# A change to a kernel

A Trainium2 kernel in raw Bass. Each change is traced through the code before it is run; then its result is given, and at the end why.

## The inputs

From the reference program:

~~~python
D_MODEL = 2048
BATCH = 1
SEQ = 512
DEPTH = 1
HEAD_DIM = 128
MIX_WIDTH = D_MODEL
N_RET_HEADS = MIX_WIDTH // HEAD_DIM // 2
N_DIFF_HEADS = MIX_WIDTH // HEAD_DIM // 2
RET_DK = HEAD_DIM
RET_DV = HEAD_DIM
RET_WIDTH = N_RET_HEADS * RET_DV
DIFF_DQK = HEAD_DIM // 2
DIFF_DV = HEAD_DIM
DIFF_WIDTH = N_DIFF_HEADS * DIFF_DV
D_FF = 4 * D_MODEL
RET_CHUNK = 128
Q_BLOCK = 128
ROPE_THETA = 500000.0
RET_THETA = 10000.0
DIFF_ROT_DIM = DIFF_DQK // 4
NORM_EPS = 1e-6
GN_EPS = 1e-5
IN_SPLITS = (RET_WIDTH, RET_WIDTH, RET_WIDTH, RET_WIDTH,
             N_DIFF_HEADS * 2 * DIFF_DQK, N_DIFF_HEADS * 2 * DIFF_DQK, DIFF_WIDTH)
IN_WIDTH = sum(IN_SPLITS)
kernel_name = "hybrid_retention_diffattn_block"
_drawn_inputs = setup_inputs
def setup_inputs(seed: int = 0) -> dict:
    key = jax.random.key(seed)
    ks = jax.random.split(key, 18)
    f32 = jnp.float32
    x = jax.random.normal(ks[0], (BATCH, SEQ, D_MODEL), f32)
    c = jax.random.normal(ks[1], (BATCH, D_MODEL), f32)
    w_ada = jax.random.normal(ks[2], (DEPTH, D_MODEL, 6 * D_MODEL), f32) * (0.5 * D_MODEL ** -0.5)
    b_ada = jax.random.normal(ks[3], (DEPTH, 6 * D_MODEL), f32) * 0.02
    norm1_w = 1.0 + 0.05 * jax.random.normal(ks[4], (DEPTH, D_MODEL), f32)
    norm2_w = 1.0 + 0.05 * jax.random.normal(ks[5], (DEPTH, D_MODEL), f32)
    w_in = jax.random.normal(ks[6], (DEPTH, D_MODEL, IN_WIDTH), f32) * D_MODEL ** -0.5
    ret_gn_w = 1.0 + 0.05 * jax.random.normal(ks[7], (DEPTH, RET_WIDTH), f32)
    diff_lq1 = 0.1 * jax.random.normal(ks[8], (DEPTH, DIFF_DQK), f32)
    diff_lk1 = 0.1 * jax.random.normal(ks[9], (DEPTH, DIFF_DQK), f32)
    diff_lq2 = 0.1 * jax.random.normal(ks[10], (DEPTH, DIFF_DQK), f32)
    diff_lk2 = 0.1 * jax.random.normal(ks[11], (DEPTH, DIFF_DQK), f32)
    diff_subln_w = 1.0 + 0.05 * jax.random.normal(ks[12], (DEPTH, DIFF_WIDTH), f32)
    w_out = jax.random.normal(ks[13], (DEPTH, MIX_WIDTH, D_MODEL), f32) * MIX_WIDTH ** -0.5
    w_mlp1 = jax.random.normal(ks[14], (DEPTH, D_MODEL, D_FF), f32) * D_MODEL ** -0.5
    w_mlp2 = jax.random.normal(ks[15], (DEPTH, D_FF, D_MODEL), f32) * D_FF ** -0.5
    final_norm_w = 1.0 + 0.05 * jax.random.normal(ks[16], (D_MODEL,), f32)
    return {"x": x, "c": c, "w_ada": w_ada, "b_ada": b_ada, "norm1_w": norm1_w,
            "norm2_w": norm2_w, "w_in": w_in, "ret_gn_w": ret_gn_w,
            "diff_lq1": diff_lq1, "diff_lk1": diff_lk1, "diff_lq2": diff_lq2,
            "diff_lk2": diff_lk2, "diff_subln_w": diff_subln_w, "w_out": w_out,
            "w_mlp1": w_mlp1, "w_mlp2": w_mlp2, "final_norm_w": final_norm_w}
def setup_inputs(seed=0):
    import zlib
    import numpy as np
    out = dict(_drawn_inputs(seed))
    spreads = {}
    factors = {'norm1_w': 3.733,
     'ret_gn_w': 8.0,
     'diff_lq1': 5.977,
     'diff_lk1': 64.0,
     'diff_lq2': 64.0,
     'diff_subln_w': 32.2,
     'norm2_w': 8.0,
     'diff_lk2': 8.0}
    for name, (base, spread) in spreads.items():
        noise = np.random.default_rng([zlib.crc32(name.encode()), seed]).standard_normal(out[name].shape)
        drawn = base * np.exp(spread * noise) if base else spread * noise
        out[name] = __import__('jax').numpy.asarray(drawn.astype(out[name].dtype))
    for name, factor in factors.items():
        out[name] = (out[name] * factor).astype(out[name].dtype)
    return out
~~~

## The kernel

This version passes the check below. Parts that the changes do not touch are left out, as marked.

~~~python
from contextlib import ExitStack
import numpy as np
import concourse.bass as bass
from concourse import mybir
F32 = mybir.dt.float32
F32R = mybir.dt.float32r
BF16 = mybir.dt.bfloat16
ALU = mybir.AluOpType
ACT = mybir.ActivationFunctionType
AX_X = mybir.AxisListType.X
P128 = 128
D = 2048
TOK = 512
# ... lines 14 to 20 left out
HALF = D // 2
# ... lines 22 to 31 left out
BLOCKS = 8
CHUNK = BLOCKS * P128
NRAW = 4
# ... lines 35 to 37 left out
MLP_GROUPS = FF // P128 // BLOCKS
# ... lines 39 to 65 left out
def ada_phase(h):
    if not isinstance(h, int):
# ... lines 68 to 82 left out
STRIP = [0, 512, 896, 1152]
STRIPS = 1280
ROWS = [0, 128, 384, 768]
V_B1, V_B, V_N1, V_N2, V_FIN, V_HEAD = 0, 32, 96, 112, 128, 144
N_VEC = 160
FORMS = (1, 2, 6, 5, 7, 3, 4)
MADE_FORMS = (5, 6, 3, 7, 1, 2, 4)
N_FORMS = len(FORMS)
FOLDED = MLP_GROUPS - 1
UNITS = 2 * FOLDED
STEPS = 2 * N_FORMS
N_STEPS = STEPS * UNITS
C_UP_END = C_MLP + 2 * BLOCKS * MLP_GROUPS
LAST_STAGES = ((("form", 5),), (("form", 6),), (("form", 3),), (("form", 7), ("piece", 0)), (("form", 1),),
               (("form", 2), ("piece", 1)), (("form", 4),), (("piece", 2),), (("piece", 3),))
STAGED_LAST = [stage for tile in LAST_STAGES for stage in tile]
LAST0 = N_FORMS * (FOLDED - 1)
N_STAGED = LAST0 + len(STAGED_LAST)
PAIR_OF = ((0, 1), (2, 2), (0, 1), (3, 3), (0, 1), (3, 3), (0, 1))
# ... lines 102 to 110 stand in the diff
def form_stage(g, form):
    if isinstance(g, int) and g == FOLDED - 1:
        return LAST0 + STAGED_LAST.index(("form", form))
    return N_FORMS * g + MADE_FORMS.index(form)
def piece_stage(q):
    return LAST0 + STAGED_LAST.index(("piece", q))
def down_row(g, m):
    return PER_GROUP * g + (C_MLP + 2 * BLOCKS + m)
def last_stages(tt):
    before = sum(len(stages) for stages in LAST_STAGES[:tt])
    return [(LAST0 + before + i, (LAST0 + before + i) % 2, kind, form) for i, (kind, form) in enumerate(LAST_STAGES[tt])]
def landed_after(r):
    s = next(Count(C_UP_END + j) for j in range(NRAW) if Count(C_UP_END + j).place(NRAW) == r)
    return 16 * s.value(NRAW, 1)
def wd_slot(n):
    return (2, 3, 1, 0)[n % 4]
class Count:
    def __init__(self, base, *terms):
        self.base, self.terms = base, terms
    def __add__(self, n):
        return Count(self.base + n, *self.terms)
    def value(self, per=1, add=0):
        total = self.base // per + add
# ... lines 134 to 148 left out
def made(s):
    if s.above(FIRST):
        return s.value(1, 1 - len(WHOLE))
    return SPLIT.index(s.base) + 1
def w_place(s):
    return (s + (KT - len(WHOLE))).place(NW) if s.above(FIRST) else SPLIT.index(s.base) % NW
def w_before(s):
# ... lines 156 to 158 left out
    i = chunks.index(s.base) - NW
    return chunks[i] + 1 if i >= 0 else None
def block_kernel(nc, x_t, c, ada, weights, vecs, lams, rot, decay, ident_in, mask_in, out):
    with ExitStack() as ctx:
        def sb(name, shape, dt=F32):
            return ctx.enter_context(nc.sbuf_tensor(name, shape, dt))
        def sem(name):
            return ctx.enter_context(nc.semaphore(name))
# ... lines 167 to 169 left out
        raw = sb("raw", [P128, NRAW, CHUNK])
        w_hi = sb("w_hi", [P128, NW, CHUNK], F32R)
        w_lo = sb("w_lo", [P128, NW, CHUNK], F32R)
# ... lines 173 to 202 left out
        pair, row = [P128, 2, TOK], [P128, TOK]
        sq, sq_head, ve = in_turn([("sq", pair, F32)], [("sq_head", row, F32), ("ve", row, F32)])
        hf, o_sb, sq_hi = in_turn([("hf", pair, F32)], [("o_sb", row, F32), ("sq_hi", row, F32R)])
        rot_a, rot_b = sb("rot_a", row), sb("rot_b", row)
        ones = rot_a[:, 0:P128]
        ssq, rs0 = in_turn([("ssq", row, F32)], [("rs0", row, F32)])
        r_all, rs1 = in_turn([("r_all", row, F32)], [("rs1", row, F32)])
        sq_lo = sb("sq_lo", row, F32R)
# ... lines 211 to 254 left out
        A_RAW, A_ACT_HI, A_ACT_LO, A_XY, A_SQ, A_ROT, A_TOP, KIB = 17408, 50176, 82944, 115712, 150528, 158720, 168960, 1024
# ... lines 256 to 260 left out
        quarters = [at("quarter_a1", [P128, 4, BLOCKS, P128], A_XY), at("quarter_a2", [P128, 4, BLOCKS, P128], A_RAW),
                    at("quarter_b1", [P128, 4, BLOCKS, P128], A_TOP + 16 * KIB),
                    at("quarter_b2", [P128, 4, BLOCKS, P128], A_TOP + 32 * KIB)]
        both = at("both", [P128, 4, 4, P128], A_TOP + 48 * KIB)
        wd_hi2 = at("wd_hi2", [P128, 2, CHUNK], A_TOP, F32R)
        wd_lo2 = at("wd_lo2", [P128, 2, CHUNK], A_TOP + 8 * KIB, F32R)
# ... lines 267 to 277 left out
        staged_kept = nc.dram_tensor("staged_kept", (N_STAGED, P128, 2048), F32, kind="Internal").ap()
# ... lines 279 to 285 left out
        def form_weights(j, form, kp):
            first, second = quarters[2 * j], quarters[2 * j + 1]
            low, high = slice(2 * kp, 2 * kp + 2), slice(4 + 2 * kp, 6 + 2 * kp)
            return {1: first[:, :, low], 2: first[:, :, high], 6: first[:, :, low], 5: both[:, :, low],
                    7: second[:, :, low], 3: second[:, :, high], 4: first[:, :, high]}[form]
# ... lines 291 to 298 left out
        raw_landed = [sem(f"raw_landed{i}") for i in range(NRAW)]
# ... lines 300 to 323 left out
        newton, half_ready, turned = sem("newton"), sem("half_ready"), sem("turned")
        first_ln, first_exp, first_newton = sem("first_ln"), sem("first_exp"), sem("first_newton")
        rotated_hi, rotated = sem("rotated_hi"), sem("rotated")
        wide_read = sem("wide_read")
        sq_lo_ready = sem("sq_lo_ready")
        y_part_ready, y_dif_ready, root_gated = sem("y_part_ready"), sem("y_dif_ready"), sem("root_gated")
        top_ready, ntop_ready, prob_ready = sem("top_ready"), sem("ntop_ready"), sem("prob_ready")
        top2_ready, ntop2_ready, prob2_ready = sem("top2_ready"), sem("ntop2_ready"), sem("prob2_ready")
        rtotal_ready, r_first_ready = sem("rtotal_ready"), sem("r_first_ready")
        second_ready, diff_ready, diff_turned = sem("second_ready"), sem("diff_ready"), sem("diff_turned")
        bank_free = [sem(f"bank_free{i}") for i in range(4)]
        relu_ready, usq_ready = sem("relu_ready"), sem("usq_ready")
        tile_half_done, x_last_ready = sem("tile_half_done"), sem("x_last_ready")
        hf_half_ready, act_hi_half_ready, act_half_ready = sem("hf_half_ready"), sem("act_hi_half_ready"), sem("act_half_ready")
        x_saved = sem("x_saved")
        sum_made, part_hi_ready, part_ready = sem("sum_made"), sem("part_hi_ready"), sem("part_ready")
        part_saved = [sem(f"part_saved{i}") for i in range(2)]
        quarter_landed = [sem(f"quarter_landed{i}") for i in range(4)]
        form_landed = [sem(f"form_landed{i}") for i in range(N_FORMS)]
# ... lines 343 to 348 stand in the diff
        last_gated, last_whole, y_meant, y_weighted = sem("last_gated"), sem("last_whole"), sem("y_meant"), sem("y_weighted")
        scaled_v, scaled_s = sem("scaled_v"), sem("scaled_s")
        out_written = sem("out_written")
        block = ctx.enter_context(nc.Block())
        @block.sync
        def _(sp):
            def load_raw(s):
                r = s.place(NRAW)
                before = s + -NRAW
                if not s.terms and before.base in WHOLE:
                    sp.wait_ge(chunk_done, before.base + 1)
                elif s.above(NRAW):
                    sp.wait_ge(lo_ready, made(before))
                sp.dma_start(raw[:, r], weights[s.value()]).then_inc(raw_landed[r], 16)
            def load_ada(a):
                r = ada_place(a)[0]
                ring = NADA if a.above(A_RET) else NADA_1
                if a.above(ring):
                    sp.wait_ge(dot_done, a.value(1, 1 - ring))
# ... lines 368 to 376 left out
            def load_phase(h, s0, slots):
                part = 0
                for j in range(len(slots)):
# ... lines 380 to 383 left out
                    if j == 2 and (not isinstance(h, int) or h < NRET):
# ... lines 385 to 388 left out
            for k in range(KT):
                for a in (2 * k, 2 * k + 1):
                    if a in HALF_ROWS:
                        load_ada_halves(HALF_ROWS.index(a))
# ... lines 393 to 404 left out
            with sp.Fori(EARLY + 1, NRET) as h:
# ... lines 406 to 410 left out
            with sp.Fori(0, 10) as i:
# ... lines 412 to 423 left out
            def load_up(s, row):
                r = s.place(NRAW)
                sp.wait_ge(lo_ready, made(s + -NRAW))
                sp.dma_start(raw[:, r], weights[row]).then_inc(raw_landed[r], 16)
            def load_quarter(q, row):
                sp.dma_start(quarters[q][:].rearrange("p m k c -> p m (k c)"),
                             weights[bass.ds(row, 4)].rearrange("m p c -> p m c")).then_inc(quarter_landed[q], 16)
            def load_form(pos, stage):
                sp.dma_start(form_sb[pos][:].rearrange("p k e t -> p (k e t)").bitcast(F32), staged_kept[stage])\
                    .then_inc(form_landed[pos], 16)
            def load_piece(q):
                sp.dma_start(piece_sb[q][:].rearrange("p k e t -> p (k e t)").bitcast(F32), staged_kept[piece_stage(q)])\
                    .then_inc(piece_landed[q], 16)
            def load_x_piece(i):
                part, d = i // 4, i % 4
                if i >= 2:
                    sp.wait_ge(x_turned, i - 1)
                sp.dma_start(x_piece[:, i % 2], x_kept[4 * d:4 * d + 4, :, half_tokens(part)].rearrange("k p t -> p k t"))\
                    .then_inc(x_piece_landed[i % 2], 16)
            def next_unit(v, q, row1, row2):
                sp.wait_ge(dlo_ready, STEPS * v - 2)
# ... lines 445 to 454 stand in the diff
                for j in range(16):
                    load_up(Count(C_MLP + j, (16, g)), PER_GROUP * g + (C_MLP + j))
            sp.wait_ge(x_saved, 16)
            load_quarter(0, down_row(0, 0))
            sp.wait_ge(part_saved[0], 16 * 4)
            sp.wait_ge(part_saved[1], 16 * 3)
            for pos in range(3):
# ... lines 462 to 467 stand in the diff
                sp.wait_ge(lo_ready, made(s + -NRAW))
                sp.dma_start(quarters[1][:, r].rearrange("p k c -> p (k c)"), weights[down_row(0, 8 + r)])\
                    .then_inc(raw_landed[r], 16)
            sp.wait_ge(chunk_done, C_UP_END)
            for pos in range(3, N_FORMS):
                load_form(pos, form_stage(0, FORMS[pos]))
            for i in range(2):
# ... lines 475 to 488 stand in the diff
            for q in range(4):
                sp.wait_ge(d_done, STEPS * (UNITS - 1) + 2 * q + 2)
                load_piece(q)
            sp.wait_ge(d_done, STEPS * (UNITS - 1) + 10)
            load_x_piece(0)
            load_x_piece(1)
            sp.wait_ge(dlo_ready, N_STEPS)
            for i in (2, 3):
                load_quarter(i, down_row(FOLDED, 4 * i))
            for i in range(4, 8):
                sp.wait_ge(dlo_ready, N_STEPS + 4 * (i - 3))
                load_quarter(i % 4, down_row(FOLDED, 4 * (i % 4)))
                load_x_piece(i - 2)
            load_x_piece(6)
            load_x_piece(7)
            def store(tb, cols, scaled, count):
                sp.wait_ge(scaled, count)
                sp.dma_start(out[tb * P128:(tb + 1) * P128, cols], y_acc[:, tb, cols]).then_inc(out_written, 16)
# ... lines 507 to 518 left out
        def _(pe):
# ... lines 520 to 539 left out
            def first_chunk(k):
# ... lines 541 to 549 left out
                pe.wait_ge(act_ready, SPLIT.index(k) + 1)
# ... lines 551 to 578 left out
            def whole_chunk(k):
                pe.wait_ge(raw_landed[k % NRAW], 16 * (k // NRAW + 1))
                pe.wait_ge(h_ready, WHOLE.index(k) + 1)
                for i in range(BLOCKS):
                    mm = pe.matmul(bank[i][:], raw[:, k % NRAW, i * P128:(i + 1) * P128], xy[:, k],
# ... lines 584 to 658 left out
            def ret_scores(hp):
                pe.wait_ge(q_ready, hp + 1)
                pe.wait_ge(k_ready, hp + 1)
                if not isinstance(hp, int) or hp > 0:
# ... lines 663 to 716 left out
            def first_tile_chunk(s, half):
                def low_half(k):
                    return (act_ready, len(SPLIT) + RESTS.index(k) + 1) if k in WHOLE else None
# ... lines 720 to 722 left out
            def project(h, s0, slots, stage):
                head1 = isinstance(h, int) and h == 1
                for j in range(slots):
                    at = j - 1 if head1 else j
                    late = stage is ret_stage and (at == 0 or at == 4 and not head1)
                    if at in stage and not late:
                        stage[at](h - 1)
# ... lines 730 to 735 left out
                    if late:
                        if head1 and at == 0:
                            pe.wait_ge(gate_ready, 1 + EARLY)
                        stage[at](h - 1)
# ... lines 740 to 752 left out
            with pe.Fori(EARLY + 1, NRET) as h:
# ... lines 754 to 756 left out
            with pe.Fori(0, 3) as i:
# ... lines 758 to 786 left out
            def form_chunk(v, j, pos, kp):
                i = 2 * pos + kp
                n, place = STEPS * v + i, STEPS * j + i
                pair = PAIR_OF[pos][j]
                pe.wait_ge(dhi_ready, n + 1)
                high, low = wd(True, place), wd(False, place)
                for kk in range(2):
                    cols = slice(kk * TOK, (kk + 1) * TOK)
                    for t in range(2):
                        tokens = slice(t * P128, (t + 1) * P128)
                        start = pos in STARTS and kp == 0 and kk == 0
                        pe.matmul(bank[2 * pair + t][:], form_sb[pos][:, 2 * kp + kk, 0, tokens], high[:, cols],
                                  start=start, stop=False, skip_group_check=True)
                        pe.matmul(bank[2 * pair + t][:], form_sb[pos][:, 2 * kp + kk, 1, tokens], high[:, cols],
                                  start=False, stop=False, skip_group_check=True)
                pe.wait_ge(dlo_ready, n + 1)
                for kk in range(2):
                    cols = slice(kk * TOK, (kk + 1) * TOK)
                    for t in range(2):
                        tokens = slice(t * P128, (t + 1) * P128)
                        mm = pe.matmul(bank[2 * pair + t][:], form_sb[pos][:, 2 * kp + kk, 0, tokens], low[:, cols],
                                       start=False, stop=kp == 1 and kk == 1, skip_group_check=True)
                mm.then_inc(d_done, 1)
            def unit(g, j):
                v = 2 * g + j
                for pos in range(N_FORMS):
                    if j == 0:
                        pe.wait_ge(form_landed[pos], 16 * g + 16)
                    if not isinstance(v, int) or N_FORMS * v + TAKEN_BEFORE[pos] > 0:
                        pe.wait_ge(p_taken, N_FORMS * v + TAKEN_BEFORE[pos])
                    if isinstance(v, int) and v < 2 and pos == 0:
                        pe.wait_ge(relu_ready, BLOCKS * MLP_GROUPS - 2 + 2 * v)
                    for kp in range(2):
                        form_chunk(v, j, pos, kp)
# ... lines 821 to 832 left out
            with pe.Fori(1, MLP_GROUPS) as g:
                with pe.Fori(0, 2) as q:
# ... lines 835 to 838 left out
            with pe.Fori(1, FOLDED) as g:
                for j in range(2):
                    unit(g, j)
            def last_product(i, kps):
# ... lines 843 to 845 left out
                for kp in kps:
# ... lines 847 to 859 left out
                    pe.wait_ge(dlo_ready, n + 1)
# ... lines 861 to 908 left out
        def _(act):
            def round_w(s):
                r, w = s.place(NRAW), w_place(s)
                act.wait_ge(raw_landed[r], 16 * s.value(NRAW, 1))
# ... lines 913 to 952 left out
            def take_gate(h, source, done, count):
                act.wait_ge(done, count)
                to = xy[:, NRET + h] if isinstance(h, int) else xy[:, bass.ds(h + NRET, 1)].squeeze(1)
                nc.scalar.activation(to, source[:], ACT.Silu).then_inc(gate_ready, 1)
            def take_v(h, s_end):
                act.wait_ge(chunk_done, s_end.value())
                if not isinstance(h, int) or h > 0:
# ... lines 960 to 974 left out
            def take_o(hp):
# ... lines 976 to 978 left out
                if not isinstance(hp, int) or hp >= 1:
# ... lines 980 to 1018 left out
            def head(h, s0, slots, stage):
                for j in range(slots):
                    head1 = isinstance(h, int) and h == 1
# ... lines 1022 to 1026 left out
                    if at in stage:
                        stage[at](h - 1)
                    if j == 5 and stage is ret_stage:
# ... lines 1030 to 1068 left out
            act.wait_ge(act_ready, len(SPLIT) + RESTS.index(11) + 1)
# ... lines 1070 to 1079 left out
            with act.Fori(EARLY + 1, NRET) as h:
# ... lines 1081 to 1085 left out
            with act.Fori(0, 3) as i:
# ... lines 1087 to 1134 left out
            def take_u(m, t, s_end, spare=None):
                act.wait_ge(chunk_done, s_end.value())
                if not isinstance(m, int) or m >= 2:
                    act.wait_ge(usq_ready, m - 1)
                nc.scalar.activation(relu[:, t % 2], bank[t if spare is None else spare][:], ACT.Relu).then_inc(relu_ready, 1)
            def stage_hi(stage, slot, kind, form, g, par):
                if not isinstance(stage, int) or stage >= 2:
                    act.wait_ge(part_saved[slot], (stage - slot) // 2 * 16 if isinstance(stage, int) else 8 * (stage - slot))
                if kind == "piece":
                    act.wait_ge(usq_ready, BLOCKS * FOLDED + 2 * form + 2)
                    nc.scalar.activation(staged_pieces[:, slot, :, 0], up_sb[1][:, 2 * form:2 * form + 2], ACT.Copy)\
                        .then_inc(part_hi_ready, 1)
                elif form in (1, 2, 4):
                    act.wait_ge(usq_ready, 8 * g + 8)
                    nc.scalar.activation(staged[:, slot, :, 0], up_block(par, form), ACT.Copy).then_inc(part_hi_ready, 1)
                else:
                    n = MADE_FORMS.index(form)
                    act.wait_ge(sum_made, 4 * g + n + 1)
                    nc.scalar.activation(staged[:, slot, :, 0], sums[:, n % 2], ACT.Copy).then_inc(part_hi_ready, 1)
            def d_hi(v, j, i):
                pos, kp = i // 2, i % 2
                n, form, g_of = STEPS * v + i, FORMS[pos], j
                first = isinstance(v, int) and v == 0
                if first and i < 2:
                    act.wait_ge(part_ready, LAST0 + STAGED_LAST.index(("form", 4)) + 1)
                elif first and i < 4:
                    act.wait_ge(chunk_done, C_UP_END)
                else:
                    act.wait_ge(d_done, n - 3)
                if form in (1, 2):
# ... lines 1165 to 1172 stand in the diff
                    for r in range(NRAW):
                        act.wait_ge(raw_landed[r], landed_after(r))
                else:
                    act.wait_ge(quarter_landed[1], 8 * v)
            def up_tile(g, tt, s, stages, par):
                for half in range(2):
                    round_w(s + (half + 1))
                take_u(8 * g + tt, tt % 4, s + 2)
                for stage, slot, kind, form in stages:
                    stage_hi(stage, slot, kind, form, g - 1, par)
            for t in range(4):
                if t == 2:
                    round_w(Count(C_MLP + 9))
                take_u(t, t, Count(C_MLP + 8))
            for t in range(4):
                for half in range(2):
                    if not (t == 0 and half == 0):
                        round_w(Count(C_MLP + 8 + 2 * t + half + 1))
                take_u(4 + t, t, Count(C_MLP + 8 + 2 * t + 2), SPARE_UP if t == 0 else None)
            with act.Fori(0, 3) as i:
# ... lines 1193 to 1197 left out
            for tt in range(7):
                up_tile(FOLDED, tt, Count(C_MLP + 16 * FOLDED + 2 * tt), last_stages(tt), 0)
# ... lines 1200 to 1202 left out
            take_u(8 * FOLDED + 7, 3, Count(C_UP_END))
            for tt in (7, 8):
                d_hi(0, 0, tt - 5)
                for stage, slot, kind, form in last_stages(tt):
                    stage_hi(stage, slot, kind, form, FOLDED - 1, 0)
            for i in range(4, STEPS):
                d_hi(0, 0, i)
            for i in range(STEPS):
                d_hi(1, 1, i)
            with act.Fori(1, FOLDED) as g:
                for j in range(2):
                    for i in range(STEPS):
                        d_hi(2 * g + j, j, i)
            def last_hi(i, kp):
                n = N_STEPS + 4 * i + kp
                act.wait_ge(d_done, n - 3)
                act.wait_ge(quarter_landed[i % 4], 16 * (LANDED_BEFORE[i % 4] + i // 4 + 1))
                nc.scalar.activation(wd_by_tile(True, n), quarters[i % 4][:, :, 2 * kp:2 * kp + 2], ACT.Copy).then_inc(dhi_ready, 1)
# ... lines 1221 to 1247 left out
            row = y_acc[:, 3, 0:HALF]
            nc.scalar.activation(row, row, ACT.Copy, scale=tok_r[:, 3:4]).then_inc(scaled_s, 1)
            row = y_acc[:, 3, HALF:HALF + TOK]
            nc.scalar.activation(row, row, ACT.Copy, scale=tok_r[:, 3:4]).then_inc(scaled_s, 1)
        @block.vector
        def _(dve):
            def rest_w(s):
                r, w = s.place(NRAW), w_place(s)
                dve.wait_ge(hi_ready, made(s))
                nc.vector.tensor_tensor(w_lo[:, w], raw[:, r], w_hi[:, w].bitcast(F32), ALU.subtract).then_inc(lo_ready, 1)
            def dot_ada(a, to, start=0.0):
                r, landed = ada_place(a)
                dve.wait_ge(ada_landed[r], 16 * landed)
                nc.vector.tensor_tensor_reduce(ada_at(r), ada_at(r), silu_c[:], 1.0, start, ALU.mult, ALU.add, to)\
# ... lines 1262 to 1265 left out
            def half_dot(n, half):
                a = HALF_ROWS[n]
                dve.wait_ge(half_landed[2 * n + half], 16)
                row, cols = ada_at(a % NADA_1), slice(half * HALF, (half + 1) * HALF)
# ... lines 1270 to 1273 left out
                nc.vector.tensor_tensor_reduce(row[:, cols], row[:, cols], silu_c[:, cols], 1.0, start,
                                               ALU.mult, ALU.add, to).then_inc(dot_done if half else half_dotted, 1)
            def first_root():
                dve.wait_ge(first_exp, 1)
                nc.vector.scalar_tensor_tensor(tok_v[:], ps_a[:, 0:TB], NORM_EPS, tok_r[:], ALU.add, ALU.mult)\
# ... lines 1279 to 1282 left out
                nc.vector.scalar_tensor_tensor(tok_r[:], tok_v[:], 1.5, tok_r[:], ALU.add, ALU.mult).then_inc(tok_r_ready, 1)
            def token_mean(n):
                dve.wait_ge(mean_done, n)
                cols = norm_columns(n)
                nc.vector.tensor_scalar(tok_v[:, cols], ps_a[:, cols], NORM_EPS, None, ALU.add).then_inc(tok_v_ready, 1)
            def normed(n, k):
# ... lines 1289 to 1295 left out
                elif k >= 2:
                    dve.wait_ge(act_ready, 2 * KT + k - 1 if n else SPLIT.index(k - 2) + 1)
# ... lines 1298 to 1300 left out
            def modulated_rest(n, k):
                shift = mod1[:, k, 1:2] if n == 0 else modr[:, 1, k:k + 1]
                dve.wait_ge(act_hi_ready, 2 * KT * n + k + 1)
                nc.vector.scalar_tensor_tensor(act_lo[:, k], hf[:, k % 2], shift, act_hi[:, k].bitcast(F32),
                                               ALU.add, ALU.subtract).then_inc(act_ready, 1)
            def whole_rest(k):
                dve.wait_ge(h_ready, WHOLE.index(k) + 1)
# ... lines 1308 to 1317 left out
            def modulated_rest_part(k, part):
                cols = half_tokens(part)
                dve.wait_ge(*((act_hi_half_ready, k + 1) if part == 0 else (act_hi_ready, 2 * KT + k + 1)))
                nc.vector.scalar_tensor_tensor(act_lo[:, k, cols], hf[:, k % 2, cols], modr[:, 1, k:k + 1],
                                               act_hi[:, k, cols].bitcast(F32), ALU.add, ALU.subtract)\
                    .then_inc(act_half_ready if part == 0 else act_ready, 1)
            def residual_part(part):
                m, cols = KT - 1, half_tokens(part)
                dve.wait_ge(*((tile_half_done, 1) if part == 0 else (chunk_done, C_MLP)))
                nc.vector.scalar_tensor_tensor(xy[:, m, cols], bank[3 + 4 * part][:, cols], modr[:, 0, m:m + 1], xy[:, m, cols],
                                               ALU.mult, ALU.add).then_inc(bank_free[3] if part == 0 else x_last_ready, 1)
            def sum_square(m):
                dve.wait_ge(sq_ready, squares(m) + 1)
                if m % KT:
                    dve.wait_ge(ssq_ready, square_sums(m))
                    nc.vector.tensor_tensor(ssq, ssq, square_at(m), ALU.add).then_inc(ssq_ready, 1)
                else:
                    nc.vector.tensor_copy(ssq, square_at(m)).then_inc(ssq_ready, 1)
            def first_square_sums():
                dve.wait_ge(x_landed[0], 16)
                nc.vector.tensor_tensor(ssq, xy[:, 0], xy[:, 0], ALU.mult).then_inc(ssq_ready, 1)
                for n, m in enumerate(ADDED_SQUARES):
# ... lines 1340 to 1344 left out
                    nc.vector.tensor_tensor(ssq, ssq, square_at(m), ALU.add).then_inc(ssq_ready, 1)
# ... lines 1346 to 1348 left out
            def rotate(h, src, s_end, read, is_k, dif):
                n = 2 * h + is_k
                if isinstance(h, int) and h == 0:
# ... lines 1352 to 1356 left out
                if not isinstance(h, int) or h > 0:
# ... lines 1358 to 1372 left out
                nc.vector.tensor_tensor(rot_a, rot_a, rot_b, ALU.add).then_inc(rotated, 1)
# ... lines 1374 to 1390 left out
            def var_eps(hp):
                dve.wait_ge(var_done, hp + 1)
                nc.vector.tensor_scalar(ve, ps_c[:], 4.0, GN_EPS, ALU.mult, ALU.add).then_inc(ve_ready, 1)
            def refine_root(hp):
# ... lines 1395 to 1399 left out
                nc.vector.scalar_tensor_tensor(rs1, rs1, 1.5, rs0, ALU.add, ALU.mult).then_inc(rs_ready, 1)
            def finish_ret(hp):
# ... lines 1402 to 1404 left out
                if isinstance(hp, int):
                    weight, to, gate = vec[:, V_HEAD + hp:V_HEAD + hp + 1], xy[:, hp], xy[:, NRET + hp]
                else:
                    weight = vec[:, bass.ds(hp + V_HEAD, 1)]
                    to, gate = xy[:, bass.ds(hp, 1)].squeeze(1), xy[:, bass.ds(hp + NRET, 1)].squeeze(1)
# ... lines 1410 to 1412 left out
            def clamp_o(hp):
                dve.wait_ge(o_done, hp + 1)
                if not isinstance(hp, int) or hp > NRET:
                    dve.wait_ge(y_dif_ready, hp - NRET)
                nc.vector.tensor_scalar(o_sb, ps_a[:], SQUARE_TOP, -SQUARE_TOP, ALU.min, ALU.max).then_inc(o_ready, 1)
            def finish_dif(hp):
# ... lines 1419 to 1422 left out
                weight = vec[:, V_HEAD + hp:V_HEAD + hp + 1] if isinstance(hp, int) else vec[:, bass.ds(hp + V_HEAD, 1)]
                to = xy[:, hp] if isinstance(hp, int) else xy[:, bass.ds(hp, 1)].squeeze(1)
                nc.vector.scalar_tensor_tensor(to, o_sb, weight, rs1, ALU.mult, ALU.mult).then_inc(y_dif_ready, 1)
            def row_tops(hp, blocks, scores, found, ready):
# ... lines 1427 to 1429 left out
                for ib, banks, at in blocks:
                    n = (ib + 1) * P128
                    for comp, acc in enumerate(banks):
                        op = nc.vector.tensor_tensor_reduce(acc[:, at:at + n], acc[:, at:at + n], mask[:, TOK - n:], 1.0, FLOOR,
                                                            ALU.add, ALU.max, top[:, 4 * comp + ib:4 * comp + ib + 1])
# ... lines 1435 to 1450 left out
            def combine(hp):
                dve.wait_ge(second_ready, hp - NRET + 1)
                for ib in range(TB):
                    cols = slice(ROWS[ib], ROWS[ib] + (ib + 1) * P128)
                    op = nc.vector.scalar_tensor_tensor(prob[:, 0, cols], prob[:, 0, cols], rtotal[:, ib:ib + 1],
                                                        prob[:, 1, cols], ALU.mult, ALU.add)
# ... lines 1457 to 1466 left out
            def modulation_sum(col, width, dots):
                dve.wait_ge(dot_done, dots)
                flat = modr[:].rearrange("p a b -> p (a b)")
                to = flat[:, bass.ds(col, width)] if not isinstance(col, int) else flat[:, col:col + width]
                bias = vec[:, bass.ds(col + V_B, width)] if not isinstance(col, int) else vec[:, V_B + col:V_B + col + width]
                nc.vector.tensor_tensor(to, partr[:, 0:width], bias, ALU.add).then_inc(modr_ready, 1)
            def head_ret(h, s0, slots, dif=False):
                part = 0
                for j in range(len(slots)):
                    head1 = isinstance(h, int) and h == 1
# ... lines 1477 to 1483 left out
                    if j == 1:
                        if not isinstance(h, int) or h > 1:
# ... lines 1486 to 1495 left out
                    for _ in range(slots[j]):
                        modulation_rest(ada_phase(h) + part, part, h - 1 if part == 0 and not (isinstance(h, int) and h == 1) else None)
# ... lines 1498 to 1501 left out
                col = COLS_8 * h + (C_LOOP - COLS_8 * (EARLY + 1)) if not isinstance(h, int) else first.base - A_RET
                modulation_sum(col, sum(slots), end.value())
            def head_dif(h, s0):
                for j in range(6):
# ... lines 1506 to 1512 left out
                    if j == 3 and not (isinstance(h, int) and h == NRET + 1):
                        finish_dif(h - 2)
                    if j == 1:
                        factors(h - 1)
                        if isinstance(h, int) and h == NRET + 1:
# ... lines 1518 to 1541 left out
            for k in range(1, KT):
# ... lines 1543 to 1551 left out
                if 2 * k + 1 in HALF_ROWS:
                    half_dot(HALF_ROWS.index(2 * k + 1), 0)
                    half_dot(HALF_ROWS.index(2 * k + 1), 1)
# ... lines 1555 to 1571 left out
            with dve.Fori(EARLY + 1, NRET) as h:
# ... lines 1573 to 1577 left out
            for e in range(2):
                op = nc.vector.tensor_tensor_reduce(lam_prod[:, e], lam_in[:, 2 * e], lam_in[:, 2 * e + 1], 1.0, 0.0,
                                                    ALU.mult, ALU.add, lam_sum[:, e:e + 1])
# ... lines 1581 to 1588 left out
            nc.vector.scalar_tensor_tensor(amul[:, 1], modr[:, 2], 1.0, vec[:, V_N2:V_N2 + KT], ALU.add, ALU.mult)\
                .then_inc(scale_ready, 1)
            head_dif(NRET + 1, Count(C_DIF + 6))
            with dve.Fori(0, 3) as i:
# ... lines 1593 to 1624 left out
            def residual(part, m, t, s_end, spare=None):
                dve.wait_ge(chunk_done, s_end.value())
                if isinstance(m, int):
                    to, gate_col = xy[:, m], modr[:, part, m:m + 1]
                else:
                    to, gate_col = xy[:, bass.ds(m, 1)].squeeze(1), modr[:, part, bass.ds(m, 1)]
                nc.vector.scalar_tensor_tensor(to, bank[t if spare is None else spare][:], gate_col, to, ALU.mult, ALU.add)\
# ... lines 1632 to 1687 left out
            def sum_stage(form, g, par):
                n = MADE_FORMS.index(form)
# ... lines 1690 to 1695 left out
                elif form == 6:
                    op = nc.vector.scalar_tensor_tensor(to, other, -1.0, up_block(par, 1), ALU.mult, ALU.subtract)
                elif form == 3:
                    op = nc.vector.scalar_tensor_tensor(to, other, -1.0, up_block(par, 2), ALU.mult, ALU.subtract)
                else:
                    op = nc.vector.tensor_tensor(to, up_block(par, 1), up_block(par, 21), ALU.subtract)
                op.then_inc(sum_made, 1)
            def stage_lo(stage, slot, kind, form, par):
                dve.wait_ge(part_hi_ready, stage + 1)
                if kind == "piece":
                    to, whole, high = staged_pieces[:, slot, :, 1], up_sb[1][:, 2 * form:2 * form + 2], staged_pieces[:, slot, :, 0]
                elif form in (1, 2, 4):
                    to, whole, high = staged[:, slot, :, 1], up_block(par, form), staged[:, slot, :, 0]
                else:
                    to, whole, high = staged[:, slot, :, 1], sums[:, MADE_FORMS.index(form) % 2], staged[:, slot, :, 0]
                nc.vector.tensor_tensor(to, whole, high.bitcast(F32), ALU.subtract).then_inc(part_ready, 1)
            def d_lo(v, j, i):
                dve.wait_ge(dhi_ready, STEPS * v + i + 1)
                nc.vector.tensor_tensor(wd_by_tile(False, STEPS * j + i), form_weights(j, FORMS[i // 2], i % 2),
                                        wd_by_tile(True, STEPS * j + i).bitcast(F32), ALU.subtract).then_inc(dlo_ready, 1)
# ... lines 1716 to 1737 stand in the diff
                dve.wait_ge(d_done, STEPS * v + 2 * pos + 2)
                opening = isinstance(v, int) and v < 2
                if not opening or pos:
                    dve.wait_ge(p_taken, N_FORMS * v + pos)
                half, right, sign = TAKE[pos]
                cols = slice(HALF * right + TOK * j, HALF * right + TOK * (j + 1))
                for t in range(2):
                    to, product = y_acc[:, 2 * half + t, cols], bank[2 * PAIR_OF[pos][j] + t][:]
                    if opening and pos in (0, 2, 3, 6):
                        op = nc.vector.tensor_scalar(to, product, float(sign), None, ALU.mult)
                    else:
                        op = nc.vector.tensor_tensor(to, to, product, ALU.add if sign > 0 else ALU.subtract)
                op.then_inc(p_taken, 1)
            def unit(v, j, late=False):
                for i in range(2 if late else 0, STEPS):
                    d_lo(v, j, i)
                    for n in (FIRST_SUMS_AT if late else SUMS_AT).get(i, ()):
                        w_sum(v, j, n)
                    if i % 2 == 0 and i >= 4:
                        take_product(v, j, (i - 4) // 2)
                    elif i in (0, 2) and not late:
# ... lines 1759 to 1765 left out
            with dve.Fori(0, 3) as i:
# ... lines 1767 to 1776 left out
            for tt in range(8):
                if tt < 7:
                    for half in range(2):
                        rest_w(Count(C_MLP + 16 * FOLDED + 2 * tt + half + 1))
                else:
                    for stage, slot, kind, form in last_stages(6):
                        stage_lo(stage, slot, kind, form, 0)
# ... lines 1784 to 1786 left out
                square_relu(8 * FOLDED + tt, 1, tt, tt)
                if tt < 4:
                    sum_stage(MADE_FORMS[tt], FOLDED - 1, 0)
                if 0 < tt < 7:
                    for stage, slot, kind, form in last_stages(tt - 1):
                        stage_lo(stage, slot, kind, form, 0)
            for tt in (7, 8):
                for stage, slot, kind, form in last_stages(tt):
                    stage_lo(stage, slot, kind, form, 0)
# ... lines 1796 to 1799 left out
            with dve.Fori(1, FOLDED - 1) as g:
# ... lines 1801 to 1803 left out
            def last_lo(i, kp):
                n = N_STEPS + 4 * i + kp
                dve.wait_ge(dhi_ready, n + 1)
                nc.vector.tensor_tensor(wd_by_tile(False, n), quarters[i % 4][:, :, 2 * kp:2 * kp + 2],
                                        wd_by_tile(True, n).bitcast(F32), ALU.subtract).then_inc(dlo_ready, 1)
# ... lines 1809 to 1812 left out
            def take_last(i):
                dve.wait_ge(d_done, N_STEPS + 4 * i + 4)
                dve.wait_ge(p_taken, N_FORMS * UNITS + i)
                for t in range(2):
                    op = nc.vector.tensor_tensor(y_block(i, t), y_block(i, t), bank[2 * P_PAIRS[i % 2] + t][:], ALU.add)
                op.then_inc(p_taken, 1)
            def finish_y(i, taken):
# ... lines 1820 to 1826 left out
                for t in range(2):
                    op = nc.vector.tensor_tensor(y_block(i, t), y_block(i, t), bank[2 * X_PAIRS[i % 2] + t][:], ALU.add)
                op.then_inc(y_whole, 1)
            def mean_of_squares(part):
# ... lines 1831 to 1834 left out
                nc.vector.tensor_scalar(tok_v[:, cols], y_square[:, cols], 1.0 / D, NORM_EPS, ALU.mult, ALU.add)\
# ... lines 1836 to 1871 left out
            for t in range(2):
# ... lines 1873 to 1876 left out
                nc.vector.tensor_tensor(y_block(7, t), y_block(7, t), product, ALU.add).then_inc(last_whole, 1)
# ... lines 1878 to 1880 left out
            row = y_acc[:, 2, 0:HALF]
            nc.vector.tensor_scalar(row, row, tok_r[:, 2:3], None, ALU.mult).then_inc(scaled_v, 1)
            row, edge = y_acc[:, 2, HALF:HALF + TOK], slice(HALF + TOK, D)
            nc.vector.tensor_scalar(row, row, tok_r[:, 2:3], None, ALU.mult)
# ... lines 1885 to 1888 left out
        def _(pool):
# ... lines 1890 to 1900 left out
            def square_rest(hp):
                pool.wait_ge(sq_head_ready, hp + 1)
                nc.gpsimd.tensor_tensor(sq_lo, sq_head, sq_hi.bitcast(F32), ALU.subtract).then_inc(sq_lo_ready, 1)
            nc.gpsimd.memset(ln_shift[:], 0.5 * float(np.log(LN_SCALE))).then_inc(half_ready, 1)
            nc.gpsimd.memset(minus_half[:], -0.5).then_inc(half_ready, 1)
            nc.gpsimd.memset(ln_eps, NORM_EPS * LN_SCALE).then_inc(half_ready, 1)
            pool.wait_ge(half_ready, 3)
            rest_q(0)
            rest_k(0)
            for h in range(1, NRET + 1):
                rest_q(h)
                square_rest(h - 1)
                rest_k(h)
            for h in range(NRET + 1, NRET + NDIF):
                rest_q(h)
                square_rest(h - 1)
                rest_k(h)
            square_rest(NRET + NDIF - 1)
            token_root(2)
# ... lines 1920 to 1929 stand in the diff
    k, m = w.shape
    return w.reshape(k // P128, P128, m // P128, P128).transpose(0, 2, 1, 3)
def tile_chunks(blocks, ms):
    n_k = blocks.shape[0]
    b = blocks[:, ms].reshape(n_k // BLOCKS, BLOCKS, len(ms), P128, P128)
    return b.transpose(2, 0, 3, 1, 4).reshape(-1, P128, CHUNK)
def first_chunks(blocks, ms):
    return blocks[:, ms].transpose(0, 2, 1, 3).reshape(-1, P128, CHUNK)
def quad_chunks(blocks, ms):
    b = blocks[:, ms].reshape(8, 2, 4, P128, P128)
    return b.transpose(0, 3, 1, 2, 4).reshape(-1, P128, CHUNK)
def weight_chunks(w_in, w_out, w1, w2):
    b_in, b_out, b_up, b_down = (blocks_of(w) for w in (w_in, w_out, w1, w2))
    first = [0, NRET, 2 * NRET] + [3 * NRET + h for h in range(EARLY + 1)]
    order = [[h, NRET + h, 2 * NRET + h] + ([3 * NRET + h] if h > EARLY else []) for h in range(1, NRET)]
    order += [[4 * NRET + d, 4 * NRET + NDIF + d, 4 * NRET + 2 * NDIF + d] for d in range(NDIF)]
    parts = [first_chunks(b_in, first)] + [tile_chunks(b_in, ms) for ms in order]
    parts += [quad_chunks(b_out, [0, 1, 2, 3]), tile_chunks(b_out, list(range(4, KT)))]
    for g in range(MLP_GROUPS):
# ... lines 1949 to 1965 left out
def rotary_tables():
    f = np.float32
    pos = np.arange(TOK, dtype=f)
    out = np.zeros((2, 2, P128, TOK), f)
    inv = f(10000.0) ** (-np.arange(0, HD, 2, dtype=f) / f(HD))
    ang = inv[:, None] * pos[None, :]
# ... lines 1972 to 1975 left out
    ang = inv[:, None] * pos[None, :]
# ... lines 1977 to 1986 left out
def kernel(x, c, w_ada, b_ada, norm1_w, norm2_w, w_in, ret_gn_w, diff_lq1, diff_lk1, diff_lq2, diff_lk2,
# ... lines 1988 to 1991 left out
    arrays = {
# ... lines 1993 to 1995 left out
        "weights": weight_chunks(w_in[0], w_out[0], w_mlp1[0], w_mlp2[0]),
# ... lines 1997 to 2011 left out
~~~

## The check

Each version is built for the chip and then run in the instruction-level simulator with its race detector on. The run must end, and the outputs must be finite and agree with the reference within bounds. A version can fail by a data race, a semaphore race, a deadlock, NaN or inf, wrong values, a read of memory that it has not written, or a refusal by the build. The simulator fills memory that was never written with NaN and refuses most reads of bytes that still belong to an earlier tile.

## Change 1, to the kernel above

~~~diff
--- before.py
+++ after.py
@@ -102,9 +102,9 @@
 TAKEN_BEFORE = (-7, -5, 1, -1, 3, 4, 5)
 STARTS = (0, 1, 3)
 TAKE = ((0, 0, 1), (0, 0, 1), (0, 1, -1), (1, 1, -1), (1, 1, -1), (0, 1, -1), (1, 0, 1))
-SUM_ORDER = ((5, 0), (6, 0), (5, 1), (6, 1), (7, 0), (7, 1), (4, 0), (4, 1))
-SUMS_AT = {0: (0,), 1: (1,), 2: (2,), 3: (3,), 5: (4,), 7: (5,), 8: (6,), 9: (7,)}
-FIRST_SUMS_AT = {2: (0, 1), 3: (2, 3), 5: (4,), 7: (5,), 8: (6,), 9: (7,)}
+SUM_ORDER = ((6, 0), (6, 1), (4, 0), (4, 1))
+SUMS_AT = {1: (0,), 2: (1,), 7: (2,), 9: (3,)}
+FIRST_SUMS_AT = {2: (0,), 3: (1,), 7: (2,), 9: (3,)}
 P_PAIRS, X_PAIRS = (0, 2), (3, 1)
 ROW_BANKS = (6, 7, 2, 3)
 LANDED_BEFORE = (7, 6, 7, 7)
@@ -343,6 +343,7 @@
         piece_landed = [sem(f"piece_landed{i}") for i in range(4)]
         dhi_ready, dlo_ready, d_done = sem("dhi_ready"), sem("dlo_ready"), sem("d_done")
         w_summed, p_taken = sem("w_summed"), sem("p_taken")
+        both_based, both_ready, seven_ready = sem("both_based"), sem("both_ready"), sem("seven_ready")
         x_piece_landed = [sem(f"x_piece_landed{i}") for i in range(2)]
         x_turned, row_spread, row_ready = sem("x_turned"), sem("row_spread"), sem("row_ready")
         y_gated, y_whole, y_squared = sem("y_gated"), sem("y_whole"), sem("y_squared")
@@ -445,10 +446,15 @@
                 load_quarter(q + 1, row2)
                 sp.wait_ge(dlo_ready, STEPS * v)
                 load_quarter(q, row1)
+            def load_both(row):
+                sp.dma_start(both[:].rearrange("p m k c -> p m (k c)"),
+                             weights[bass.ds(row, 4), :, 0:TOK].rearrange("m p c -> p m c")).then_inc(both_based, 16)
             def next_forms(g):
                 for pos in range(N_FORMS):
                     sp.wait_ge(d_done, 2 * STEPS * g + (STEPS + 2 * pos + 2))
                     load_form(pos, form_stage(g + 1, FORMS[pos]))
+                    if pos == 3:
+                        load_both(down_row(g + 1, 0))
             for j in range(16):
                 load_up(Count(C_MLP + j), C_MLP + j)
             with sp.Fori(1, MLP_GROUPS - 1) as g:
@@ -462,6 +468,8 @@
                 load_form(pos, form_stage(0, FORMS[pos]))
             for j in range(16):
                 load_up(Count(C_MLP + 16 * FOLDED + j), C_MLP + PER_GROUP * FOLDED + j)
+            sp.wait_ge(part_ready, LAST0 + STAGED_LAST.index(("form", 7)) + 1)
+            load_both(down_row(0, 0))
             for j in range(4):
                 s = Count(C_UP_END + j)
                 r = s.place(NRAW)
@@ -475,14 +483,20 @@
                 sp.wait_ge(part_saved[i], 16 * ((N_STAGED + 1 - i) // 2))
             load_quarter(2, down_row(0, 4))
             load_quarter(3, down_row(0, 12))
+            sp.wait_ge(dlo_ready, 8)
+            load_both(down_row(0, 4))
             with sp.Fori(0, FOLDED - 2) as g:
                 next_unit(2 * g + 1, 0, down_row(g + 1, 0), down_row(g + 1, 8))
                 next_forms(g)
                 next_unit(2 * g + 2, 2, down_row(g + 1, 4), down_row(g + 1, 12))
+                sp.wait_ge(dlo_ready, STEPS * (2 * g + 2) + 8)
+                load_both(down_row(g + 1, 4))
             g = FOLDED - 2
             next_unit(2 * g + 1, 0, down_row(g + 1, 0), down_row(g + 1, 8))
             next_forms(g)
             next_unit(2 * g + 2, 2, down_row(g + 1, 4), down_row(g + 1, 12))
+            sp.wait_ge(dlo_ready, STEPS * (2 * g + 2) + 8)
+            load_both(down_row(g + 1, 4))
             sp.wait_ge(dlo_ready, STEPS * (UNITS - 1))
             for i in range(2):
                 load_quarter(i, down_row(FOLDED, 4 * i))
@@ -1165,8 +1179,12 @@
                     act.wait_ge(quarter_landed[2 * j], 8 * (v - j) + 16)
                 elif form == 3:
                     act.wait_ge(quarter_landed[2 * j + 1], 8 * (v - j) + 16) if j else second_quarter(v)
+                elif form == 5:
+                    act.wait_ge(both_ready, 16 * v + 16)
+                elif form == 7:
+                    act.wait_ge(seven_ready, 16 * v + 16)
                 else:
-                    act.wait_ge(w_summed, 8 * v + {6: 2, 5: 1, 7: 5, 4: 7}[form] + (kp if form in (7, 4) else 2 * kp))
+                    act.wait_ge(w_summed, 4 * v + {6: 1, 4: 3}[form] + kp)
                 nc.scalar.activation(wd_by_tile(True, STEPS * j + i), form_weights(j, form, kp), ACT.Copy).then_inc(dhi_ready, 1)
             def second_quarter(v):
                 if isinstance(v, int) and v == 0:
@@ -1716,22 +1734,17 @@
             def w_sum(v, j, n):
                 form, kp = SUM_ORDER[n]
                 to = form_weights(j, form, kp)
-                b11, b12, b21, b22 = (form_weights(j, f, kp) for f in (1, 7, 2, 3))
-                if form == 5:
+                b21, b22 = (form_weights(j, f, kp) for f in (2, 3))
+                if form == 6:
                     if isinstance(v, int) and v == 0:
                         for r in range(NRAW):
                             dve.wait_ge(raw_landed[r], landed_after(r))
                     else:
                         dve.wait_ge(quarter_landed[2 * j + 1], 8 * (v - j) + 16 * j)
-                    dve.wait_ge(quarter_landed[2 * j], 8 * (v - j) + 16)
-                    op = nc.vector.tensor_tensor(to, b11, b12, ALU.add)
-                elif form == 6:
-                    dve.wait_ge(w_summed, 8 * v + n)
+                    dve.wait_ge(both_ready, 16 * v + 16)
                     op = nc.vector.tensor_tensor(to, form_weights(j, 5, kp), b22, ALU.add)
-                elif form == 7:
-                    op = nc.vector.tensor_tensor(to, b12, b22, ALU.add)
                 else:
-                    dve.wait_ge(w_summed, 8 * v + 2 * kp + 2)
+                    dve.wait_ge(w_summed, 4 * v + kp + 1)
                     op = nc.vector.tensor_tensor(to, form_weights(j, 6, kp), b21, ALU.add)
                 op.then_inc(w_summed, 1)
             def take_product(v, j, pos):
@@ -1920,10 +1933,34 @@
             token_root(3)
             pool.wait_ge(hf_ready, 2 * KT)
             pool.dma_start(x_kept.rearrange("k p t -> p k t"), xy[:]).then_inc(x_saved, 16)
+            def add_both(v, row):
+                pool.wait_ge(both_based, 16 * v + 16)
+                pool.dma_start(both[:].rearrange("p m k c -> p m (k c)"),
+                               weights[bass.ds(row, 4), :, 0:TOK].rearrange("m p c -> p m c"), accum_op=ALU.add)\
+                    .then_inc(both_ready, 16)
+            def add_seven(v, j, row):
+                if isinstance(v, int) and v == 0:
+                    for r in range(NRAW):
+                        pool.wait_ge(raw_landed[r], landed_after(r))
+                else:
+                    pool.wait_ge(quarter_landed[2 * j + 1], 8 * (v - j) + 16 * j)
+                pool.dma_start(quarters[2 * j + 1][:, :, 0:4].rearrange("p m k c -> p m (k c)"),
+                               weights[bass.ds(row, 4), :, TOK:CHUNK].rearrange("m p c -> p m c"), accum_op=ALU.add)\
+                    .then_inc(seven_ready, 16)
             for stage in range(N_STAGED):
+                if stage == N_STAGED - 2:
+                    add_both(0, down_row(0, 8))
                 pool.wait_ge(part_ready, stage + 1)
                 pool.dma_start(staged_kept[stage], staged[:, stage % 2].rearrange("p k e t -> p (k e t)").bitcast(F32))\
                     .then_inc(part_saved[stage % 2], 16)
+            add_seven(0, 0, down_row(0, 8))
+            add_seven(1, 1, down_row(0, 12))
+            add_both(1, down_row(0, 12))
+            with pool.Fori(1, FOLDED) as g:
+                add_seven(2 * g, 0, down_row(g, 8))
+                add_both(2 * g, down_row(g, 8))
+                add_seven(2 * g + 1, 1, down_row(g, 12))
+                add_both(2 * g + 1, down_row(g, 12))
             token_root(4)
             token_root(5)
 def blocks_of(w):
~~~

### Trace

1. Hunks, in order.
- `SUM_ORDER`, `SUMS_AT`, `FIRST_SUMS_AT`: eight vector sums a unit become four, for forms 6 and 4.
- Semaphores `both_based`, `both_ready`, `seven_ready` are new.
- SP gains `load_both`, called in `next_forms` at `pos == 3`, before the quarter 1 loads, after quarter 3, and after each `next_unit(2g+2, ...)`.
- Act: form 5 waits `both_ready`, form 7 `seven_ready`, forms 6 and 4 new `w_summed` counts.
- DVE `w_sum`: forms 5 and 7 go; form 6 waits `both_ready`.
- Pool: `add_both` and `add_seven`, accumulating DMAs into `both` and the low half of `quarters[2j+1]`.

2. Do the new sums keep their meaning? `both` is [128, 4, 4, 128], 8 KiB. The base is columns 0:512 of rows 0 to 3 (b11), and `add_both(0, down_row(0, 8))` adds columns 0:512 of rows 8 to 11 (b12). The old form 5 was b11 + b12. `add_seven` adds columns 512:1024 of rows 8 to 11 onto `quarters[1][:, :, 0:4]`, giving b12 + b22, the old form 7. For j = 1 the rows are 4 and 12, matching quarters 2 and 3. The values agree, and no remaining sum needs the original b12 in SBUF.

3. Are the accumulating DMAs legal? Both are `pool.dma_start(..., accum_op=ALU.add)` from DRAM to SBUF in float32. The Trainium skill's DMA page ties accumulate to the software path on GpSimd and warns that the destination must not be touched in flight. Partitions lead the SBUF side. Legal.

4. `w_summed` counts. For v = 0: sums (6,0), (6,1), (4,0), (4,1) make 1, 2, 3, 4. Act waits `4*v + {6: 1, 4: 3}[form] + kp`: 1, 2 and 3, 4. The DVE waits `4*v + kp + 1` for form 4: 1, 2. At v = 5 the base is 20 throughout. Form 6 overwrites form 1's low half from i = 1, after `d_lo` of i = 0 and 1, which waited `dhi_ready`; the vector's removed wait on `quarter_landed[2*j]` is covered because Act's form 1 waits it before `dhi_ready`. Form 4 at i = 7 and 9 follows form 2's reads at i = 2 and 3. Closed.

5. Can `both` be refilled too early? Base 0 waits `part_ready` for form 7, the last stage taken from `sums`; the allocation of `sums` is left out, so that overlay is not decided here. Base 1 waits `dlo_ready` 8, which is `d_lo` i = 7, the second half of form 5. Base 2 waits `d_done` at 14 + 8 = 22, unit 1's i = 7. Base 3 waits `dlo_ready` 36 = 28 + 8. The last is v = UNITS - 1. Form 6's reads of `both` come earlier, and reach `d_lo` 7 through `w_summed` and `dhi_ready`. Every refill follows the readers.

6. Does `both` have unordered counts? `add_both(v)` waits `both_based` 16v + 16, and base v + 1 starts only after unit v's form 5, which needed `both_ready` 16v + 16. One DMA on each semaphore is outstanding at a time. Closed by those waits.

7. Deadlock? SP's wait for form 7 comes after all sixteen last up-loads are issued, and the vector reaches `stage_lo` of form 7 at tt = 4 without quarter 1. Pool at stage LAST0 + 9 waits for base 0, whose condition is part_ready LAST0 + 4, already needed by earlier saves. SP's wait at `dlo_ready` 8 needs base 0, quarters 0 and 1 and form loads, all issued. For v = 2: quarter 1 after `dlo_ready` 12, base 2 after `d_done` 22, quarter 3 after 26, none waiting on a later item. No cycle appears.

8. Quarter data under `add_seven`. v = 0 waits `raw_landed[r]` for all four pieces; v = 1 waits `quarter_landed[3]` at 16; v = 2 waits `quarter_landed[1]` at 16; v = 3 waits `quarter_landed[3]` at 32. Each is the load for that unit. Form 6 reads blocks 4 to 7 of the quarter while the DMA writes blocks 0 to 3, so the bytes are disjoint. The reload at `dlo_ready` 14v + 12 follows form 7's readers if those readers waited properly for the accumulate.

9. Does Act's wait establish that? Act waits `seven_ready` at `16 * v + 16`, so 16 for v = 0. Pool issues `add_seven(0, 0, down_row(0, 8))` and then `add_seven(1, 1, down_row(0, 12))`, each with `.then_inc(seven_ready, 16)`. Between them only `quarter_landed[3]` >= 16 is waited. That load waits for `part_saved` of all stages, and those DMAs are not `add_seven(0)`. So is the first accumulate complete when the second is issued? No line says so.

10. The skill's DMA page says a DMA's 16 arrives as separate increments from engines that finish independently, and that two DMAs in flight on one semaphore let a later one's early completions fill the count for the earlier; it adds that one queue does not order completion. With `add_seven(0)` at, say, 12 and `add_seven(1)` at 4, Act passes 16 and reads `quarters[1]` low while an accumulate is unfinished.

11. Is an indirect order available? Act's form 7 in unit 0 is i = 8; `add_seven(1)` needs nothing from it. In the loop, `add_seven(2g)` follows quarter 1's load and `add_seven(2g+1)` follows quarter 3's. For g = 1 those follow `dlo_ready` 12 and 26, and the `both_based` 48 wait between them follows `d_done` 22. All three precede unit 2's use of `seven_ready` 48. So the pair 2, 3 can overlap as well. The existing code separates overlapping transfers: `part_saved` has two semaphores by slot and `form_landed` has one per position. `seven_ready` is one counter for two buffers.

12. Weighing: sums, refills, operands and progress hold. What remains is `seven_ready`, whose wait for 16 can be met by increments of either of two unordered DMAs. It is a structural fault on the semaphore itself, met in the first unit; the stale read behind it is a consequence. The forecast is a semaphore race, with the residual chance that same-queue Pool DMAs are counted as finishing in order.

Verdict before the run: it fails with a semaphore race (chance of passing: 24 in 100).

### Result

The version failed with a semaphore race.

~~~text
SemaphoreRace: Pool (I-11472) increments semaphore 238:seven_ready from 16 to 32 and is not ordered after Activation (I-8182)'s wait for it >= 16, which can be met by Pool (I-11470) (incremented it to 16) and also by this update: on hardware the wait may pass after either.
~~~

## Trying a fix

Steps 9 to 11 found it: Pool I-11470 is `add_seven(0)`, I-11472 is `add_seven(1)`, and Activation's I-8182 waits for `seven_ready` >= 16. A repair must issue each accumulate after the previous one's full count; waiting in `add_seven` covers every pair without another semaphore.

~~~diff
--- before.py
+++ after.py
@@ -1944,4 +1944,5 @@
                         pool.wait_ge(raw_landed[r], landed_after(r))
                 else:
+                    pool.wait_ge(seven_ready, 16 * v)
                     pool.wait_ge(quarter_landed[2 * j + 1], 8 * (v - j) + 16 * j)
                 pool.dma_start(quarters[2 * j + 1][:, :, 0:4].rearrange("p m k c -> p m (k c)"),
~~~

Before unit v's accumulate, Pool now waits for 16 * v, the whole count of all earlier ones, so its increments follow those counted by Activation's wait. `add_seven(0)` depends on nothing later, and each earlier accumulate needs only quarter loads that precede it, so no cycle is added. `both_based` and `both_ready` already alternate through waits. The residual risk is an overlay of `both` in left-out lines, hidden by the first message. Chance of passing: 80 in 100.

The patched version failed with a data race.

~~~text
RaceCondition: Single-core race (core 0)
WRITE(quarter_b1_56) without proper synchronization with prior op READ(quarter_b1_56) which is DVE instruction #1307, but this WRITE is only synchronized with DVE instructions through #1305.
Prior Instruction I-10576 : DVE TensorTensor wait:S[dhi_ready]>=15 out=[dt.float32r@w_lo_set+1024:[[2048, 128], [128, 4], [512, 2], [1, 128]]] in=[dt.float32@quarter_b1_56_set:[[4096, 128], [1024, 4], [1, 256]], dt.float32@w_hi_set+1024:[[2048, 128], [128, 4], [512, 2], [1, 128]]] op=AluOpType.subtract  update:S[dlo_ready]++1
Current Instruction I-10585 : DVE TensorTensor wait:S[both_ready]>=32 out=[dt.float32@quarter_b1_56_set:[[4096, 128], [1024, 4], [1, 256]]] in=[dt.float32@both_58_set:[[2048, 128], [512, 4], [1, 256]], dt.float32@quarter_b2_57_set+512:[[4096, 128], [1024, 4], [1, 256]]] op=AluOpType.add  update:S[w_summed]++1
~~~

### A second try, on top of the first

The first fault is gone: no semaphore race is reported and the run reaches unit 1, where a second fault shows. I-10576 waits `dhi_ready` >= 15 = 14 + 1, so it is `d_lo` of v = 1, i = 0, reading form 1's low half of `quarter_b1`. I-10585 waits `both_ready` >= 32 and is sum (6, 0), overwriting that half. DVE order does not establish that the read completed: synchronization reaches only #1305, and the read is #1307. The old form 6 waited `w_summed` at 8 * v + n, on a form 5 sum issued after that read; change 1 dropped this with form 5. The sum must wait for `dlo_ready` at 14 * v + kp + 1, so (6, 1) is mended too. Form 4 follows `take_product` 1, whose `d_done` wait covers `d_lo` 2 and 3.

~~~diff
--- before.py
+++ after.py
@@ -1743,4 +1743,5 @@
                         dve.wait_ge(quarter_landed[2 * j + 1], 8 * (v - j) + 16 * j)
                     dve.wait_ge(both_ready, 16 * v + 16)
+                    dve.wait_ge(dlo_ready, STEPS * v + kp + 1)
                     op = nc.vector.tensor_tensor(to, form_weights(j, 5, kp), b22, ALU.add)
                 else:
~~~

Form 1's half kp is read by `d_lo` at i = kp, which raises `dlo_ready` to 14 * v + kp + 1, so the new wait orders exactly that read before the overwrite. Both reads precede their sums in DVE order, in `SUMS_AT` and, likely, before the late first unit, so no deadlock follows. `d_lo` 7 still covers the reads of `both`. A further hidden overlap at a later unit or in left-out lines remains possible. Chance of passing: 84 in 100.

The patched version passed the check.

The run confirms that the `dlo_ready` wait ends the reported race, with form 4 left unpatched; the patched version was not run on a chip. Together the two waits remove both reported faults and keep the change. That the first unit's `d_lo` 0 and 1 come before its sums rests on left-out lines; the run's end supports it. The earlier wait in `add_seven` gives up any overlap between accumulates of the two buffers; a `seven_ready` counter per `j` would keep it. The first try's "must" is therefore too strong: an increment is also safe when it is ordered after the wait, and with a counter per `j` the next accumulate on it is, because the quarter's reload follows form 7's readers. The first try's "residual risk" was wrong: the fault that followed was no overlay.

## Why change 1 failed

Two rules decide the case. The Trainium skill's DMA page says that DMA engines finish independently, so two DMAs in flight on one semaphore can fill each other's count. Before the change, form 7 was a vector sum counted on `w_summed`, whose increments all came from one engine in its program order. On a chip, Act and the vector could read `quarters[1]` half accumulated (harm on a chip not run).

The second rule is the race detector's: an overwrite on the vector engine needs a wait that reaches the earlier read, or an explicit drain between the two, because issue order does not show that the read has finished. The old form 6 got that order as a by-product of waiting for its operand, a form 5 sum. Once a DMA makes the operand, `both_ready` orders the data but not the overwrite, so the order has to be stated separately. What a chip would do with that overwrite was not run.

The trace in hindsight. Steps 9 and 10 decided the first failure, and both hold. Step 11's later pair, units 2 and 3, can overlap as traced; the patched version orders that pair too.

Step 4 is false where it calls the overwrite of form 1 closed. It rested on the vector's issue order and on the `dhi_ready` waits, which come before the reads, and the second run refuted that; what it says of the removed wait on `quarter_landed[2*j]` holds. Its form 4 half came out safe for another reason: the `d_done` wait of `take_product`, not the order of issue. Step 12's "sums, refills, operands and progress hold" falls with step 4 as far as the sums go.

Step 5 left the overlay of `both` on `sums` open because the allocation is left out; the patched version keeps those loads, and its pass supports the printed waits in the simulator only.

To carry over. Where several DMAs increment one semaphore, as when accumulating DMAs replace vector work, check whether the next DMA that increments it is ordered after the wait on the previous count or after the increments counted there; a wait on its own input gives that order only if that input was itself loaded after one of the two. Check as well what the removed instructions' waits ordered by the way, such as an overwrite after an earlier read on the same engine.
